# Relative-position bias table: how the per-head bias line is laid out, staged through DRAM and read by the attention scores

A Trainium2 kernel in Tile, reviewed for correctness before it was run.

## The reference

~~~python
import math
import jax, jax.numpy as jnp
from jax import lax
import numpy as np
D_MODEL = 1024
BATCH = 1
SEQ = 512
DEPTH = 1
MIX_WIDTH = D_MODEL
POOL_WIDTH = MIX_WIDTH // 2
POOL_WINDOWS = (2, 4, 8, 16)
POOL_GROUPS = len(POOL_WINDOWS)
POOL_CH = POOL_WIDTH // POOL_GROUPS
ATTN_WIDTH = MIX_WIDTH - POOL_WIDTH
HEAD_DIM = 64
ATTN_HEADS = ATTN_WIDTH // HEAD_DIM
IN_COLS = POOL_WIDTH + 3 * ATTN_WIDTH
BLOCK = 256
TOP_K_BLOCKS = 3
QCHUNK = 64
NUM_BUCKETS = 32
MAX_DISTANCE = 1024
D_FF = 4 * D_MODEL
PLE_DIM = 256
EPS = 1e-6
NEG = -1e30
kernel_name = "hybrid_pool_moba_layer"
def rmsnorm(x, g):
    xf = x.astype(jnp.float32)
    y = xf * lax.rsqrt(jnp.mean(xf * xf, axis=-1, keepdims=True) + EPS)
    return (y * g.astype(jnp.float32)).astype(x.dtype)
def t5_bucket(rel):
    n = jnp.maximum(rel, 0)
    max_exact = NUM_BUCKETS // 2
    nf = jnp.maximum(n, 1).astype(jnp.float32)
    large = max_exact + (jnp.log(nf / max_exact) / math.log(MAX_DISTANCE / max_exact)
                         * (NUM_BUCKETS - max_exact)).astype(jnp.int32)
    large = jnp.minimum(large, NUM_BUCKETS - 1)
    return jnp.where(n < max_exact, n, large)
def pool_mixer(u, w_pool, scale):
    B, S, _ = u.shape
    ug = u.astype(jnp.float32).reshape(B, S, POOL_GROUPS, POOL_CH)
    c = jnp.pad(jnp.cumsum(ug, axis=1), ((0, 0), (1, 0), (0, 0), (0, 0)))
    t = jnp.arange(S)
    outs = []
    for g, w in enumerate(POOL_WINDOWS):
        cg = c[:, :, g]
        lagged = jnp.pad(cg, ((0, 0), (w, 0), (0, 0)))[:, 1:S + 1]
        cnt = jnp.minimum(t + 1, w).astype(jnp.float32)[None, :, None]
        outs.append((cg[:, 1:] - lagged) / cnt - ug[:, :, g])
    d = jnp.stack(outs, axis=2)
    y = jnp.einsum('bsgc,gcd->bsgd', d, w_pool.astype(jnp.float32))
    return (y.reshape(B, S, POOL_WIDTH) * scale.astype(jnp.float32)).astype(u.dtype)
def moba_attention(q, k, v, rel_bias):
    B, S, H, Dh = q.shape
    nb = -(-S // BLOCK)
    sp = nb * BLOCK
    pad = ((0, 0), (0, sp - S), (0, 0), (0, 0))
    q, k, v = [jnp.pad(a, pad).transpose(0, 2, 1, 3) for a in (q, k, v)]
    kb = k.reshape(B, H, nb, BLOCK, Dh)
    vb = v.reshape(B, H, nb, BLOCK, Dh)
    kbar = jnp.mean(kb.astype(jnp.float32), axis=3)
    pos = jnp.arange(sp)
    qblk = pos // BLOCK
    ksel = min(TOP_K_BLOCKS, nb)
    bscore = jnp.einsum('bhsd,bhnd->bhsn', q.astype(jnp.float32), kbar)
    past = jnp.arange(nb)[None, :] < qblk[:, None]
    bscore = jnp.where(past[None, None], bscore, NEG)
    _, idx = lax.top_k(bscore, ksel)
    valid = jnp.arange(ksel)[None, :] < qblk[:, None]
    tab = rel_bias.T.astype(jnp.float32)
    scale = HEAD_DIM ** -0.5
    bi = jnp.arange(B)[:, None, None, None]
    hi = jnp.arange(H)[None, :, None, None]
    hi5 = jnp.arange(H)[None, :, None, None, None]
    def chunk(ci):
        s0 = ci * QCHUNK
        qc = lax.dynamic_slice_in_dim(q, s0, QCHUNK, axis=2)
        ic = lax.dynamic_slice_in_dim(idx, s0, QCHUNK, axis=2)
        vc = lax.dynamic_slice_in_dim(valid, s0, QCHUNK, axis=0)
        qpos = s0 + jnp.arange(QCHUNK)
        kg = kb[bi, hi, ic]
        vg = vb[bi, hi, ic]
        kpos_sel = ic[..., None] * BLOCK + jnp.arange(BLOCK)
        bias_sel = tab[hi5, t5_bucket(qpos[None, None, :, None, None] - kpos_sel)]
        l_sel = jnp.einsum('bhqd,bhqjkd->bhqjk', qc, kg).astype(jnp.float32) * scale + bias_sel
        l_sel = jnp.where(vc[None, None, :, :, None], l_sel, NEG)
        ob0 = (s0 // BLOCK) * BLOCK
        ko = lax.dynamic_slice_in_dim(k, ob0, BLOCK, axis=2)
        vo = lax.dynamic_slice_in_dim(v, ob0, BLOCK, axis=2)
        rel_own = qpos[:, None] - (ob0 + jnp.arange(BLOCK))[None, :]
        bias_own = tab[:, t5_bucket(rel_own)]
        l_own = jnp.einsum('bhqd,bhkd->bhqk', qc, ko).astype(jnp.float32) * scale + bias_own[None]
        l_own = jnp.where((rel_own >= 0)[None, None], l_own, NEG)
        logits = jnp.concatenate([l_sel.reshape(B, H, QCHUNK, ksel * BLOCK), l_own], axis=-1)
        pr = jax.nn.softmax(logits, axis=-1).astype(v.dtype)
        p_sel = pr[..., :ksel * BLOCK].reshape(B, H, QCHUNK, ksel, BLOCK)
        p_own = pr[..., ksel * BLOCK:]
        return (jnp.einsum('bhqjk,bhqjkd->bhqd', p_sel, vg)
                + jnp.einsum('bhqk,bhkd->bhqd', p_own, vo))
    outs = lax.map(chunk, jnp.arange(sp // QCHUNK))
    out = outs.transpose(1, 2, 0, 3, 4).reshape(B, H, sp, Dh)[:, :, :S]
    return out.transpose(0, 2, 1, 3)
def setup_inputs(seed: int = 0) -> dict:
    key = jax.random.key(seed)
    ks = jax.random.split(key, 16)
    f32 = jnp.float32
    nrm = lambda k, shape, fan: jax.random.normal(k, shape, f32) * (fan ** -0.5)
    gain = lambda k: 1.0 + 0.02 * jax.random.normal(k, (DEPTH, D_MODEL), f32)
    return {
        "x": jax.random.normal(ks[0], (BATCH, SEQ, D_MODEL), f32),
        "p": jax.random.normal(ks[1], (DEPTH, BATCH, SEQ, PLE_DIM), f32),
        "w_in": nrm(ks[2], (DEPTH, D_MODEL, IN_COLS), D_MODEL),
        "w_pool": nrm(ks[3], (DEPTH, POOL_GROUPS, POOL_CH, POOL_CH), POOL_CH),
        "pool_scale": 1.0 + 0.02 * jax.random.normal(ks[4], (DEPTH, POOL_WIDTH), f32),
        "w_out": nrm(ks[5], (DEPTH, MIX_WIDTH, D_MODEL), MIX_WIDTH),
        "rel_bias": 0.5 * jax.random.normal(ks[6], (NUM_BUCKETS, ATTN_HEADS), f32),
        "g_mix_pre": gain(ks[7]),
        "g_mix_post": gain(ks[8]),
        "g_mlp_pre": gain(ks[9]),
        "g_mlp_post": gain(ks[10]),
        "w_up": nrm(ks[11], (DEPTH, D_MODEL, D_FF), D_MODEL),
        "w_down": nrm(ks[12], (DEPTH, D_FF, D_MODEL), D_FF),
        "w_ple_proj": nrm(ks[13], (DEPTH, PLE_DIM, D_MODEL), PLE_DIM),
        "w_ple_gate": nrm(ks[14], (DEPTH, D_MODEL, D_MODEL), D_MODEL),
    }
def reference(x, p, w_in, w_pool, pool_scale, w_out, rel_bias, g_mix_pre, g_mix_post,
              g_mlp_pre, g_mlp_post, w_up, w_down, w_ple_proj, w_ple_gate):
    B, S, _ = x.shape
    h = x
    for i in range(DEPTH):
        a = rmsnorm(h, g_mix_pre[i])
        z = a @ w_in[i]
        z_pool = z[..., :POOL_WIDTH]
        q = z[..., POOL_WIDTH:POOL_WIDTH + ATTN_WIDTH].reshape(B, S, ATTN_HEADS, HEAD_DIM)
        k = z[..., POOL_WIDTH + ATTN_WIDTH:POOL_WIDTH + 2 * ATTN_WIDTH].reshape(B, S, ATTN_HEADS, HEAD_DIM)
        v = z[..., POOL_WIDTH + 2 * ATTN_WIDTH:].reshape(B, S, ATTN_HEADS, HEAD_DIM)
        y_pool = pool_mixer(z_pool, w_pool[i], pool_scale[i])
        y_attn = moba_attention(q, k, v, rel_bias).reshape(B, S, ATTN_WIDTH)
        mix = jnp.concatenate([y_pool, y_attn.astype(y_pool.dtype)], axis=-1) @ w_out[i]
        h = h + rmsnorm(mix, g_mix_post[i])
        m = rmsnorm(h, g_mlp_pre[i])
        f = jnp.square(jax.nn.relu(m @ w_up[i])) @ w_down[i]
        h = h + rmsnorm(f, g_mlp_post[i])
        h = h + jax.nn.sigmoid(h @ w_ple_gate[i]) * (p[i] @ w_ple_proj[i])
    return h
_first_inputs = setup_inputs
def setup_inputs(seed=0):
    import zlib
    import numpy as np
    out = dict(_first_inputs(seed))
    spreads = {}
    factors = {'pool_scale': 4.091,
     'g_mix_pre': 3.852,
     'g_mix_post': 4.154,
     'g_mlp_pre': 4.442,
     'g_mlp_post': 5.272}
    for name, (base, spread) in spreads.items():
        noise = np.random.default_rng([zlib.crc32(name.encode()), seed]).standard_normal(out[name].shape)
        drawn = base * np.exp(spread * noise) if base else spread * noise
        out[name] = __import__('jax').numpy.asarray(drawn.astype(out[name].dtype))
    for name, factor in factors.items():
        out[name] = (out[name] * factor).astype(out[name].dtype)
    return out
_drawn_inputs = setup_inputs
def setup_inputs(seed=0):
    import zlib
    import numpy as np
    out = dict(_drawn_inputs(seed))
    spreads = {}
    factors = {'pool_scale': 2.805,
     'g_mix_post': 7.561,
     'g_mlp_pre': 24.722,
     'g_mlp_post': 41.384,
     'rel_bias': 4.977,
     'w_ple_gate': 21.648,
     'p': 5.963,
     'w_ple_proj': 5.944}
    for name, (base, spread) in spreads.items():
        noise = np.random.default_rng([zlib.crc32(name.encode()), seed]).standard_normal(out[name].shape)
        drawn = base * np.exp(spread * noise) if base else spread * noise
        out[name] = __import__('jax').numpy.asarray(drawn.astype(out[name].dtype))
    for name, factor in factors.items():
        out[name] = (out[name] * factor).astype(out[name].dtype)
    return out
~~~

## The kernel before

This version passed the check below.

~~~python
import math
from contextlib import ExitStack
import concourse.bass as bass
import concourse.tile as tile
from concourse import mybir
from concourse.masks import make_identity
from concourse._compat import with_exitstack
F32 = mybir.dt.float32
F32R = mybir.dt.float32r
AF = mybir.ActivationFunctionType
ALU = mybir.AluOpType
P = 128
NB = 32
MAX_DIST = 1024
EPS = 1e-6
NEG = -1e30
BIG = 3.0e38
UD = 1024
RAW = 3
SLOTS = 4
MORE = 2
NCH = 4
AHEAD = 5
def bucket_starts(n):
    exact = NB // 2
    starts = list(range(exact))
    for i in range(NB - exact):
        starts.append(math.ceil(exact * (MAX_DIST / exact) ** (i / (NB - exact)) - 1e-9))
    return [s for s in starts if s < n]
@with_exitstack
def hybrid_layer(ctx: ExitStack, tc: tile.TileContext, x, p, w_in, w_pool, pool_scale, w_out,
                 rel_bias, g_mix_pre, g_mix_post, g_mlp_pre, g_mlp_post, w_up, w_down,
                 w_ple_proj, w_ple_gate, out):
    nc = tc.nc
    S, D = x.shape[1], x.shape[2]
    H = rel_bias.shape[1]
    FF = w_up.shape[2]
    PW = pool_scale.shape[1]
    AW = D - PW
    DH = AW // H
    NT, ND = S // P, D // P
    NG = w_pool.shape[1]
    PLE = p.shape[3]
    NPK = PLE // P
    HALF = D // 2
    FC = FF // NCH // P
    LO, HI = slice(0, HALF), slice(HALF, D)
    x2, p2, out2 = x[0], p[0, 0], out[0]
    w_in, w_pool, w_out = w_in[0], w_pool[0], w_out[0]
    w_up, w_down = w_up[0], w_down[0]
    w_ple_proj, w_ple_gate = w_ple_proj[0], w_ple_gate[0]
    const = ctx.enter_context(tc.tile_pool(name="const", bufs=1))
    small = ctx.enter_context(tc.tile_pool(name="small", bufs=8))
    wts = ctx.enter_context(tc.tile_pool(name="wts", bufs=1))
    act = ctx.enter_context(tc.tile_pool(name="act", bufs=1))
    ps = ctx.enter_context(tc.tile_pool(name="ps", bufs=1, space=bass.MemoryType.PSUM))
    def psum(tag, bufs, shape=(P, 512)):
        return ps.tile(list(shape), F32, tag=tag, bufs=bufs, name=f"ps_{tag}")
    def one():
        return psum("one", 3)
    def four():
        return psum("four", 3)
    def f32(ap):
        return ap.bitcast(F32)
    units, groups, loaded = [], {}, {}
    def rows(group, w, k0, nk, c0, cols, order=None):
        per = UD // cols
        for k in order or range(0, nk, per):
            src = w[(k0 + k) * P:(k0 + k + per) * P, c0:c0 + cols]
            groups.setdefault(group, []).append(len(units))
            units.append((src.rearrange("(k q) c -> q k c", q=P), per, k))
    qc, kc, vc = PW, PW + AW, PW + 2 * AW
    rows("e0", w_ple_proj, 0, NPK, 0, 512)
    rows("v", w_in, 0, ND, vc, 512)
    fill = [["q1", "k1<"], ["k1>", "p3"], ["q2", "k2<"], ["k2>", "p2"], ["q3", "k3<"],
            ["k3>", "p1"], ["p0"], []]
    for name in ["q0", "k0"] + [n for n in sum(fill, []) if n[-1] != ">"]:
        base = {"q": qc, "k": kc, "p": 0}[name[0]]
        rows(name[:2], w_in, 0, ND, base + int(name[1]) * P, P)
    for hf in range(2):
        rows(f"o{hf}", w_out, 0, ND, hf * HALF, 512, (2, 4, 0, 6))
    rows("e1", w_ple_proj, 0, NPK, HALF, 512)
    for c in range(NCH):
        for f in range(FC):
            rows(f"u{c}_{f}", w_up, 0, ND, (c * FC + f) * P, P)
        for hf in range(2):
            rows(f"d{c}_{hf}", w_down, c * FC, FC, hf * HALF, 512)
    for hf in range(2):
        rows(f"s{hf}", w_ple_gate, 0, ND, hf * HALF, 512)
    by_pool = set(range(1, groups["u0_0"][0] + AHEAD + 3)) - set(groups["v"][1::2])
    def split(dst_hi, dst_lo, src, lo=None):
        nc.scalar.copy(dst_hi, src)
        return (lo or nc.vector).tensor_tensor(dst_lo, src, f32(dst_hi), op=ALU.subtract)
    free = [(wts, s) for s in range(SLOTS)]
    nxt, landed, made = [0], {}, {}
    def load():
        while free and nxt[0] < len(units):
            i = nxt[0]
            nxt[0] += 1
            pool, s = free.pop(0)
            src, n, _ = units[i]
            raw = wts.tile([P, UD], F32, tag="raw", bufs=RAW, name="raw")
            hi = pool.tile([P, UD], F32R, tag=f"wh{s}", bufs=1, name=f"wh{s}")
            lo = pool.tile([P, UD], F32R, tag=f"wl{s}", bufs=1, name=f"wl{s}")
            raw_k = raw.rearrange("q (k c) -> q k c", k=n)
            parts = 1 if i else n
            for part in range(parts):
                k = slice(part * n // parts, (part + 1) * n // parts)
                landed[i] = nc.sync.dma_start(raw_k[:, k, :], src[:, k, :]).ins
            for part in range(parts):
                c = slice(part * UD // parts, (part + 1) * UD // parts)
                made[i] = split(hi[:, c], lo[:, c], raw[:, c],
                                nc.gpsimd if i in by_pool else nc.vector).ins
            loaded[i] = [t.rearrange("q (k c) -> q k c", k=n) for t in (hi, lo)] + [(pool, s)]
    def done(u):
        free.append(loaded.pop(u)[2])
        load()
    def three(o, sh, sl, mh, ml, start, stop):
        nc.tensor.matmul(o, sh, mh, start=start, stop=False)
        nc.tensor.matmul(o, sh, ml, start=False, stop=False)
        nc.tensor.matmul(o, sl, mh, start=False, stop=stop)
    def features(group, ah, al, o, c=slice(0, None), last=True):
        (u,) = groups[group]
        wh, wl, _ = loaded[u]
        for k in range(ND):
            three(o, wh[:, k, :], wl[:, k, :], ah[:, k, c], al[:, k, c], k == 0, k == ND - 1)
        if last:
            done(u)
    def tokens(group, ah, al, ts, os, last, c=slice(0, None)):
        us = groups[group]
        for u in us:
            wh, wl, _ = loaded[u]
            _, n, k = units[u]
            for t, o in zip(ts, os):
                col = slice(t * P, (t + 1) * P)
                for j in range(n):
                    three(o, ah[:, k + j, col], al[:, k + j, col], wh[:, j, c], wl[:, j, c],
                          u == us[0] and j == 0, u == us[-1] and j == n - 1)
            if last:
                done(u)
    ident = const.tile([P, P], F32, name="ident")
    make_identity(nc, ident)
    eps = const.tile([P, 1], F32, name="eps")
    nc.vector.memset(eps, EPS)
    def table(f, after):
        t = small.tile([P, 1], F32, tag="table", bufs=2, name="table")
        nc.scalar.activation(t, after, f)
    def spread(pool, g, name):
        t = pool.tile([P, D], F32, name=name)
        src = bass.AP(tensor=g.tensor, offset=g.offset, ap=[[0, P], [1, D]])
        nc.sync.dma_start(t, src)
        return t
    isd = 1.0 / math.sqrt(D)
    def mean_square(acc, src, junk):
        nc.scalar.activation(junk, src, AF.Square, scale=isd, accum_out=acc)
    def rstd(ms, more):
        s = small.tile([P, 1], F32, name="rs_s")
        nc.scalar.activation(s, ms, AF.Sqrt, bias=more)
        v = small.tile([P, 1], F32, name="rs_v")
        nc.vector.tensor_add(v, ms, more)
        r = small.tile([P, 1], F32, name="rs_r")
        nc.vector.reciprocal(r, s)
        e = small.tile([P, 1], F32, name="rs_e")
        nc.vector.scalar_tensor_tensor(e, r, v, r, op0=ALU.mult, op1=ALU.mult)
        nc.vector.tensor_scalar(e, e, -0.5, 1.5, op0=ALU.mult, op1=ALU.add)
        o = small.tile([P, 1], F32, name="rs_o")
        nc.vector.tensor_mul(o, r, e)
        return o
    def to_features(src, dst_h, dst_l, t, b0, b1):
        for b in range(b0, b1, 4):
            tp = psum("tp", 2, (P, 4, P))
            for k in range(4):
                turned = nc.tensor.transpose(
                    tp[:, k, :], src[:, (b - b0 + k) * P:(b - b0 + k + 1) * P], ident)
            c = slice(t * P, (t + 1) * P)
            split(dst_h[:, b:b + 4, c], dst_l[:, b:b + 4, c], tp)
        return turned.ins
    keep = ctx.enter_context(tc.tile_pool(name="keep", bufs=1))
    pp = [keep.tile([P, NT, HALF], F32, name="pp0")]
    pT_h = keep.tile([P, NPK, S], F32R, name="pT_h")
    pT_l = keep.tile([P, NPK, S], F32R, name="pT_l")
    aT_h = act.tile([P, ND, S], F32R, tag="aTh", name="aT_h")
    aT_l = act.tile([P, ND, S], F32R, tag="aTl", name="aT_l")
    xt = x2.rearrange("(t q) d -> t q d", q=P)
    ypool = tc.alloc_tile_pool(name="ypool", bufs=1, side="right", reuse_waits="tile")
    Yh = ypool.tile([P, ND, S], F32R, name="Yh")
    Yl = ypool.tile([P, ND, S], F32R, name="Yl")
    begin = tc.alloc_tile_pool(name="begin", bufs=1, side="right", reuse_waits="tile")
    p_sb = begin.tile([P, NT, PLE], F32, name="p_sb")
    for k in range(NPK):
        c = slice(k * P, (k + 1) * P)
        nc.sync.dma_start(p_sb[:, :, c], p2[:, c].rearrange("(t q) c -> q t c", q=P))
    table(AF.Sqrt, eps)
    xs = [begin.tile([P, D], F32, name=f"x{t}") for t in range(NT)]
    held = free[1:]
    del free[1:]
    load()
    nc.sync.dma_start(xs[0], xt[0])
    gpre = spread(begin, g_mix_pre, "gpre")
    for k in range(NPK):
        tp = psum("tp", 2, (P, 4, P))
        for t in range(NT):
            nc.tensor.transpose(tp[:, t, :], p_sb[:, t, k * P:(k + 1) * P], ident)
        split(pT_h[:, k, :], pT_l[:, k, :], tp.rearrange("q t c -> q (t c)"))
    nc.sync.dma_start(xs[1], xt[1])
    free.extend(held)
    load()
    with tc.issue_after(landed[groups["v"][2]]):
        for t in range(2, NT):
            nc.sync.dma_start(xs[t], xt[t])
    for t in range(NT):
        ms = small.tile([P, 1], F32, name="ms")
        an = begin.tile([P, D], F32, tag="an", bufs=2, name="an")
        mean_square(ms, xs[t], an)
        r = rstd(ms, eps)
        for hf in range(2):
            c = slice(hf * HALF, (hf + 1) * HALF)
            nc.vector.scalar_tensor_tensor(an[:, c], xs[t][:, c], r, gpre[:, c],
                                           op0=ALU.mult, op1=ALU.mult)
            to_features(an[:, c], aT_h, aT_l, t, 4 * hf, 4 * hf + 4)
    def embed(hf, bank, ts):
        for t in ts:
            o = bank()
            tokens(f"e{hf}", pT_h, pT_l, [t], [o], t == NT - 1)
            (nc.scalar.copy if hf else nc.vector.tensor_copy)(pp[hf][:, t, :], o)
    embed(0, four, range(NT))
    table(AF.Exp, r)
    begin.release()
    with (tc.tile_pool(name="att", bufs=1, side="right", reuse_waits="tile") as att,
          tc.tile_pool(name="heads", bufs=1, side="right", reuse_waits="tile") as heads):
        vs = att.tile([P, NT, H, 2, DH], F32R, name="vs")
        for t in range(NT):
            o = four()
            tokens("v", aT_h, aT_l, [t], [o], t == NT - 1)
            split(vs[:, t, :, 0, :], vs[:, t, :, 1, :], o.rearrange("q (h d) -> q h d", h=H))
        W = S + P
        tab = const.tile([H, NB], F32, name="tab")
        nc.sync.dma_start(tab, rel_bias.rearrange("b h -> h b"))
        line = heads.tile([H, W], F32, name="line")
        starts = bucket_starts(S)
        with tc.issue_after(made[groups["v"][2]]):
            for b, s0 in enumerate(starts):
                e = starts[b + 1] if b + 1 < len(starts) else S
                nc.gpsimd.tensor_copy(line[:, S - e:S - s0], tab[:, b:b + 1].to_broadcast([H, e - s0]))
            nc.gpsimd.memset(line[:, S:], NEG)
        lines = []
        for h in range(0, H, 2):
            rep = tc.dram_tile([2, P, W], F32, name=f"lines{h}")
            nc.sync.dma_start(rep, line[h:h + 2, None, :].to_broadcast([2, P, W]))
            lines.append(rep)
        def bias_tile(h):
            t = heads.tile([P, S], F32, tag="T", bufs=2, name="T")
            rep = lines[h // 2]
            off = rep.offset + (h % 2) * P * W + P - 1
            nc.sync.dma_start(t, bass.AP(tensor=rep.tensor, offset=off, ap=[[W - 1, P], [1, S]]))
            return t
        prow = const.tile([NG, P], F32, name="prow")
        nc.sync.dma_start(prow, pool_scale[0].rearrange("(g c) -> g c", c=P))
        wp = att.tile([P, NG, P], F32, tag="S3", bufs=2, name="wp")
        nc.sync.dma_start(wp, w_pool.rearrange("g c d -> c g d"))
        wph = heads.tile([P, NG, P], F32R, name="wph")
        wpl = heads.tile([P, NG, P], F32R, name="wpl")
        split(wph, wpl, wp)
        psc = const.tile([P, NG], F32, name="psc")
        tpp = psum("tp", 2)
        nc.tensor.transpose(tpp[:, :NG], prow, ident[:NG, :NG])
        nc.vector.tensor_copy(psc, tpp[:, :NG])
        PAD = 16
        cnt = const.tile([P, PAD], F32, name="cnt")
        nc.gpsimd.iota(cnt, pattern=[[1, PAD]], base=1, channel_multiplier=0,
                       allow_small_or_imprecise_dtypes=True)
        rc = const.tile([P, PAD], F32, name="rc")
        nc.vector.reciprocal(rc, cnt)
        def pool_group(g):
            w = 2 << g
            o = one()
            features(f"p{g}", aT_h, aT_l, o)
            u = heads.tile([P, PAD + S], F32, tag="pu", bufs=1, name="pu")
            nc.gpsimd.memset(u[:, :PAD], 0.0)
            nc.scalar.copy(u[:, PAD:], o)
            cur, s = u, 1
            while s < w:
                nxt = heads.tile([P, PAD + S], F32, tag="pw", bufs=2, name="pw")
                nc.gpsimd.memset(nxt[:, :PAD], 0.0)
                nc.gpsimd.tensor_tensor(nxt[:, PAD:], cur[:, PAD:], cur[:, PAD - s:PAD - s + S],
                                        op=ALU.add)
                cur, s = nxt, 2 * s
            m = w - 1
            e = small.tile([P, PAD], F32, name="edge", bufs=2)
            nc.vector.tensor_mul(e[:, :m], cur[:, PAD:PAD + m], rc[:, :m])
            nc.vector.tensor_sub(e[:, :m], e[:, :m], u[:, PAD:PAD + m])
            d = u[:, PAD:]
            nc.vector.scalar_tensor_tensor(d, cur[:, PAD:], 1.0 / w, d, op0=ALU.mult,
                                           op1=ALU.subtract)
            nc.vector.tensor_copy(d[:, :m], e[:, :m])
            dh = heads.tile([P, S], F32R, tag="dh", bufs=1, name="dh")
            dl = heads.tile([P, S], F32R, tag="dl", bufs=1, name="dl")
            split(dh, dl, d)
            return g, dh, dl
        def pool_out(g, dh, dl):
            o = one()
            three(o, wph[:, g, :], wpl[:, g, :], dh, dl, True, True)
            nc.scalar.activation(Yh[:, g, :], o, AF.Copy, scale=psc[:, g:g + 1])
            nc.vector.scalar_tensor_tensor(Yl[:, g, :], o, psc[:, g:g + 1], f32(Yh[:, g, :]),
                                           op0=ALU.mult, op1=ALU.subtract)
        scale = DH ** -0.5
        half = [slice(0, DH), slice(DH, P)]
        qs, ks, kl = {}, {}, {}
        begun = {}
        def project(name):
            j, part, name = int(name[1]), name[2:], name[:2]
            o = begun.pop(name) if part == ">" else one()
            if part == "<":
                begun[name] = o
                features(name, aT_h, aT_l, o[:, :S // 2], slice(0, S // 2), False)
                return
            c = slice(S // 2 if part else 0, S)
            features(name, aT_h, aT_l, o[:, c], c)
            if name[0] == "q":
                for i in range(2):
                    a, b = half[i], half[1 - i]
                    t = heads.tile([P, S], F32R, tag="qs", bufs=3, name="qs")
                    nc.scalar.activation(t[a], o[a], AF.Copy, scale=scale)
                    nc.vector.scalar_tensor_tensor(t[b], o[a], scale, f32(t[a]), op0=ALU.mult,
                                                   op1=ALU.subtract)
                    qs[2 * j + i] = t
            else:
                lo = heads.tile([P, S], F32R, tag="kl", bufs=2, name="kl")
                for i in range(2):
                    a, b = half[i], half[1 - i]
                    t = heads.tile([P, S], F32R, tag="ks", bufs=3, name="ks")
                    split(t[a], lo[a], o[a])
                    nc.scalar.copy(t[b], o[a])
                    ks[2 * j + i] = t
                kl[j] = lo
        def scores(h, T):
            r = half[h % 2]
            q, k, lo = qs[h], ks[h], kl[h // 2]
            probs = []
            for t in range(NT):
                w = (t + 1) * P
                wide = max(w, 2 * P)
                c = slice(t * P, (t + 1) * P)
                o = four()
                nc.tensor.matmul(o[:, :wide], q[:, c], k[:, :wide], start=True, stop=False)
                nc.tensor.matmul(o[:, :wide], q[r, c], lo[r, :wide], start=False, stop=True)
                st = small.tile([P, 4], F32, name="st", bufs=10)
                a = att.tile([P, w], F32, tag=f"S{t}", bufs=2, name="a")
                lag = S - w
                nc.vector.tensor_tensor_reduce(a, o[:, :w], T[:, lag:lag + w], -1.0, BIG,
                                               ALU.add, ALU.min, st[:, 0:1])
                nc.scalar.activation(a, a, AF.Exp, bias=st[:, 0:1], scale=-1.0,
                                     accum_out=st[:, 1:2])
                nc.vector.reciprocal(st[:, 2:3], st[:, 1:2])
                nc.vector.tensor_scalar(a, a, st[:, 2:3], None, op0=ALU.mult)
                probs.append(a)
            return probs
        STEP = S - P
        LEN = STEP * (NT - 1) + S
        def turn(probs):
            ph = att.tile([P, LEN], F32R, tag="ph", bufs=1, name="ph")
            pl = att.tile([P, LEN], F32R, tag="pl", bufs=1, name="pl")
            z = slice(STEP * (NT - 1) + S - 2 * P, STEP * (NT - 1) + S - P)
            nc.gpsimd.memset(f32(ph[:, z]), 0.0)
            nc.gpsimd.memset(f32(pl[:, z]), 0.0)
            for t in range(NT):
                tp = psum("tp", 2, (P, 4, P))
                for k in range(t + 1):
                    nc.tensor.transpose(tp[:, k, :], probs[t][:, k * P:(k + 1) * P], ident)
                dst = [bass.AP(tensor=a.tensor, offset=a.offset + t * P,
                               ap=[list(a.ap[0]), [STEP, t + 1], [1, P]]) for a in (ph, pl)]
                split(*dst, tp[:, :t + 1, :])
            return ph, pl
        pair = []
        def values(h, ph, pl):
            o = one()
            for k in range(NT):
                q0 = min(k * P, S - 2 * P)
                v = vs[:, k, h, :, :].rearrange("q a d -> q (a d)")
                c = slice(STEP * k + q0, STEP * k + S)
                nc.tensor.matmul(o[:, q0:], v, ph[:, c], start=k == 0, stop=False)
                nc.tensor.matmul(o[:, q0:], v, pl[:, c], start=False, stop=k == NT - 1)
            r, j = half[h % 2], NG + h // 2
            if h % 2 == 0:
                pair[:] = [att.tile([P, S], F32, tag="y", bufs=1, name="y")]
            y = pair[0]
            nc.scalar.copy(y[r], o[half[1]])
            nc.vector.tensor_add(y[r], y[r], o[half[0]])
            if h % 2:
                split(Yh[:, j, :], Yl[:, j, :], y)
        project("q0")
        project("k0")
        pend, pooled = None, []
        T = bias_tile(0)
        for h in range(H):
            probs = scores(h, T)
            if h + 1 < H:
                T = bias_tile(h + 1)
            before = len(pooled)
            for name in fill[h]:
                if name[0] == "p":
                    pooled.append(pool_group(int(name[1])))
                else:
                    project(name)
            if pend is not None:
                values(*pend)
            pend = (h, *turn(probs))
            for _ in range(before):
                pool_out(*pooled.pop(0))
        values(*pend)
    wmore = ctx.enter_context(tc.tile_pool(name="wmore", bufs=1, reuse_waits="tile"))
    free.extend((wmore, SLOTS + s) for s in range(MORE))
    load()
    mlp = ctx.enter_context(tc.tile_pool(name="mlp", bufs=1, reuse_waits="tile"))
    mid = tc.alloc_tile_pool(name="mid", bufs=1, reuse_waits="tile")
    h_sb = mlp.tile([P, NT, D], F32, name="h_sb")
    pp.append(mlp.tile([P, NT, HALF], F32, name="pp1"))
    gpost, gmlp = spread(mid, g_mix_post, "gpost"), spread(mid, g_mlp_pre, "gmlp")
    for t in range(NT):
        nc.sync.dma_start(h_sb[:, t, :], xt[t])
    table(AF.Sqrt, probs[NT - 1][:, 0:1])
    def junk(n):
        return mlp.tile([P, n], F32, tag="rq", bufs=4, name="junk")
    ts = list(range(NT))
    ms0 = [small.tile([P, 1], F32, name="ms0") for _ in ts]
    mg = [mid.tile([P, D], F32, name=f"mg{t}") for t in ts]
    os = [four(), four(), four(), one()]
    tokens("o0", Yh, Yl, ts, os, True)
    for t in ts:
        mean_square(ms0[t], os[t], junk(HALF))
        nc.vector.tensor_scalar(ms0[t], ms0[t], EPS, None, op0=ALU.add)
        nc.vector.tensor_mul(mg[t][:, LO], os[t], gpost[:, LO])
    mT_h = act.tile([P, ND, S], F32R, tag="aTh", name="mT_h")
    mT_l = act.tile([P, ND, S], F32R, tag="aTl", name="mT_l")
    for t in ts:
        o = four() if t else one()
        tokens("o1", Yh, Yl, [t], [o], t == NT - 1)
        with tc.high_priority():
            ms = small.tile([P, 1], F32, name="ms")
            mean_square(ms, o, junk(HALF))
            m, h = mg[t], h_sb[:, t, :]
            nc.vector.tensor_mul(m[:, HI], o, gpost[:, HI])
            r = rstd(ms, ms0[t])
            nc.vector.scalar_tensor_tensor(h, m, r, h, op0=ALU.mult, op1=ALU.add)
            ms = small.tile([P, 1], F32, name="ms")
            mean_square(ms, h, m)
            r = rstd(ms, eps)
            for hf in range(2):
                c = slice(hf * HALF, (hf + 1) * HALF)
                nc.vector.scalar_tensor_tensor(m[:, c], h[:, c], r, gmlp[:, c], op0=ALU.mult,
                                               op1=ALU.mult)
                turned = to_features(m[:, c], mT_h, mT_l, t, 4 * hf, 4 * hf + 4)
        if t == 1:
            first_half = turned
    embed(1, one, ts[:2])
    with tc.issue_after(first_half):
        embed(1, one, ts[2:])
    mid.release()
    ypool.release()
    late = ctx.enter_context(tc.tile_pool(name="late", bufs=1, side="right", reuse_waits="tile"))
    end = ctx.enter_context(tc.tile_pool(name="end", bufs=1, reuse_waits="tile"))
    facc = end.tile([P, NT, D], F32, name="facc")
    gfin = spread(end, g_mlp_post, "gfin")
    fs = [small.tile([P, 2], F32, name="fs") for _ in ts]
    def up(c, f, fh, fl, cols=slice(0, S), last=True):
        n = cols.stop - cols.start
        o = one()[:, :n]
        features(f"u{c}_{f}", mT_h, mT_l, o, cols, last)
        r = mlp.tile([P, n], F32, tag="rq", bufs=4, name="r")
        q = mlp.tile([P, n], F32, tag="rq", bufs=4, name="q")
        nc.scalar.activation(r, o, AF.Relu)
        nc.vector.tensor_mul(q, r, r)
        split(fh[:, f, cols], fl[:, f, cols], q)
    for c in range(NCH):
        if c == 1:
            table(AF.Sigmoid, facc[:, 0, 0:1])
        fh = late.tile([P, FC, S], F32R, tag="fh", bufs=1, name="fh")
        fl = late.tile([P, FC, S], F32R, tag="fl", bufs=1, name="fl")
        ahead = AHEAD if c == 0 else 0
        for f in range(ahead):
            up(c, f, fh, fl, slice(0, S // 2), False)
        for f in range(FC):
            up(c, f, fh, fl, slice(S // 2 if f < ahead else 0, S))
        for hf in range(2):
            cc = slice(hf * HALF, (hf + 1) * HALF)
            if c < NCH - 1:
                os = [four(), four(), four(), one()]
                tokens(f"d{c}_{hf}", fh, fl, ts, os, True)
                for t in ts:
                    if c == 0:
                        nc.scalar.copy(facc[:, t, cc], os[t])
                    else:
                        nc.vector.tensor_add(facc[:, t, cc], facc[:, t, cc], os[t])
                continue
            if hf == 0:
                hT_h = act.tile([P, ND, S], F32R, tag="aTh", name="hT_h")
                hT_l = act.tile([P, ND, S], F32R, tag="aTl", name="hT_l")
            for t in ts:
                o = four()
                tokens(f"d{c}_{hf}", fh, fl, [t], [o], t == NT - 1)
                with tc.high_priority():
                    d, h = facc[:, t, :], h_sb[:, t, :]
                    nc.vector.tensor_add(d[:, cc], d[:, cc], o)
                    mean_square(fs[t][:, hf:hf + 1], d[:, cc], junk(HALF))
                    nc.vector.tensor_mul(d[:, cc], d[:, cc], gfin[:, cc])
                    if hf == 0:
                        nc.vector.tensor_scalar(fs[t][:, 0:1], fs[t][:, 0:1], EPS, None, op0=ALU.add)
                        continue
                    r = rstd(fs[t][:, 1:2], fs[t][:, 0:1])
                    for b in range(2):
                        bb = slice(b * HALF, (b + 1) * HALF)
                        nc.vector.scalar_tensor_tensor(h[:, bb], d[:, bb], r, h[:, bb],
                                                       op0=ALU.mult, op1=ALU.add)
                        to_features(h[:, bb], hT_h, hT_l, t, 4 * b, 4 * b + 4)
    ot = out2.rearrange("(t q) d -> t q d", q=P)
    for hf in range(2):
        for t in ts:
            tail = hf == 1 and t == NT - 1
            for c0, n in ((0, HALF // 2), (HALF // 2, HALF // 2)) if tail else ((0, HALF),):
                cc = slice(hf * HALF + c0, hf * HALF + c0 + n)
                o = four()[:, :n]
                tokens(f"s{hf}", hT_h, hT_l, [t], [o], t == NT - 1 and c0 + n == HALF,
                       slice(c0, c0 + n))
                g = mlp.tile([P, n], F32, tag="rq", bufs=4, name="g")
                nc.scalar.activation(g, o, AF.Sigmoid)
                nc.vector.tensor_mul(g, g, pp[hf][:, t, c0:c0 + n])
                nc.vector.tensor_add(g, g, h_sb[:, t, cc])
                nc.sync.dma_start(ot[t][:, cc], g)
_INS = ['x', 'p', 'w_in', 'w_pool', 'pool_scale', 'w_out', 'rel_bias', 'g_mix_pre', 'g_mix_post',
        'g_mlp_pre', 'g_mlp_post', 'w_up', 'w_down', 'w_ple_proj', 'w_ple_gate']
_OUTS = [((1, 512, 1024), 'float32')]
def kernel(**inputs):
    import numpy as _np
    import concourse.bacc as _bacc
    import concourse.tile as _tile
    from concourse import mybir as _mybir
    from concourse.bass_utils import run_bass_kernel_spmd as _run
    nc = _bacc.Bacc("TRN2", target_bir_lowering=False, num_devices=1)
    arrays, args = {}, []
    for name in _INS:
        a = _np.ascontiguousarray(inputs[name])
        arrays[f"in_{name}_dram"] = a
        args.append(nc.dram_tensor(f"in_{name}_dram", a.shape, _mybir.dt.from_np(a.dtype), kind="ExternalInput").ap())
    for i, (shape, dtype) in enumerate(_OUTS):
        dt = _mybir.dt.from_np(_np.dtype(dtype))
        args.append(nc.dram_tensor(f"out_{i}_dram", shape, dt, kind="ExternalOutput").ap())
    with _tile.TileContext(nc, schedule_with_timeline_sim=True) as tc:
        hybrid_layer(tc, *args)
    r = _run(nc, [arrays], core_ids=[0])
    got = tuple(r.results[0][f"out_{i}_dram"] for i in range(len(_OUTS)))
    return got[0]
~~~

## The change

The relative bias depends only on query position minus key position, so one line of 640 values per head holds everything the score tiles need. The line is now stored in order of rising distance, with the masked part in front, and written to DRAM once as `[H, W]` instead of 128 times per head. Each head's tile `T` is loaded with overlapping rows that each start one element later. The score step reads a prefix of `T` back to front so that the distance falls as the key index rises. This removes about 2.6 MB of DRAM writes and leaves the logits the same.

~~~diff
--- before.py
+++ after.py
@@ -238,23 +238,22 @@
         nc.sync.dma_start(tab, rel_bias.rearrange("b h -> h b"))
         line = heads.tile([H, W], F32, name="line")
         starts = bucket_starts(S)
         with tc.issue_after(made[groups["v"][2]]):
+            nc.gpsimd.memset(line[:, :P], NEG)
             for b, s0 in enumerate(starts):
                 e = starts[b + 1] if b + 1 < len(starts) else S
-                nc.gpsimd.tensor_copy(line[:, S - e:S - s0], tab[:, b:b + 1].to_broadcast([H, e - s0]))
-            nc.gpsimd.memset(line[:, S:], NEG)
-        lines = []
-        for h in range(0, H, 2):
-            rep = tc.dram_tile([2, P, W], F32, name=f"lines{h}")
-            nc.sync.dma_start(rep, line[h:h + 2, None, :].to_broadcast([2, P, W]))
-            lines.append(rep)
+                nc.gpsimd.tensor_copy(line[:, P + s0:P + e],
+                                      tab[:, b:b + 1].to_broadcast([H, e - s0]))
+        lines = tc.dram_tile([H, W], F32, name="lines")
+        nc.sync.dma_start(lines, line)
         def bias_tile(h):
             t = heads.tile([P, S], F32, tag="T", bufs=2, name="T")
-            rep = lines[h // 2]
-            off = rep.offset + (h % 2) * P * W + P - 1
-            nc.sync.dma_start(t, bass.AP(tensor=rep.tensor, offset=off, ap=[[W - 1, P], [1, S]]))
+            off = lines.offset + h * W + 1
+            nc.sync.dma_start(t, bass.AP(tensor=lines.tensor, offset=off, ap=[[1, P], [1, S]]))
             return t
+        def backwards(t, n):
+            return bass.AP(tensor=t.tensor, offset=t.offset + n - 1, ap=[list(t.ap[0]), [-1, n]])
         prow = const.tile([NG, P], F32, name="prow")
         nc.sync.dma_start(prow, pool_scale[0].rearrange("(g c) -> g c", c=P))
         wp = att.tile([P, NG, P], F32, tag="S3", bufs=2, name="wp")
         nc.sync.dma_start(wp, w_pool.rearrange("g c d -> c g d"))
@@ -345,10 +344,9 @@
                 nc.tensor.matmul(o[:, :wide], q[:, c], k[:, :wide], start=True, stop=False)
                 nc.tensor.matmul(o[:, :wide], q[r, c], lo[r, :wide], start=False, stop=True)
                 st = small.tile([P, 4], F32, name="st", bufs=10)
                 a = att.tile([P, w], F32, tag=f"S{t}", bufs=2, name="a")
-                lag = S - w
-                nc.vector.tensor_tensor_reduce(a, o[:, :w], T[:, lag:lag + w], -1.0, BIG,
+                nc.vector.tensor_tensor_reduce(a, o[:, :w], backwards(T, w), -1.0, BIG,
                                                ALU.add, ALU.min, st[:, 0:1])
                 nc.scalar.activation(a, a, AF.Exp, bias=st[:, 0:1], scale=-1.0,
                                      accum_out=st[:, 1:2])
                 nc.vector.reciprocal(st[:, 2:3], st[:, 1:2])
~~~

## The check

The check is the build for the chip, then a run in the instruction-level simulator with its race detector on. The run must end, and the outputs must be finite and agree with the reference within bounds. The ways it can end:

A. it passes
B. a data race: two accesses to the same memory (SBUF, PSUM or DRAM) that nothing orders, a PSUM bank conflict among them
C. a semaphore race: a wait that different increments can meet, or an increment or clear that is not ordered with a wait and can change what the wait sees
D. deadlock or hang: instructions wait on each other for ever, whether the build finds the cycle, the simulator stops, or the run times out
E. NaN or inf turns up in an output or on the way
F. wrong values: finite, but they differ from the reference by more than the check allows
G. a read of memory that was never written or still holds another tile's data, or an access out of bounds
H. the build refuses the kernel: no space, an operand or instruction that the hardware rules do not allow, or a check of the builder such as low-precision accumulation
I. the chip stops the program with an error

## The review, before the run

**Index algebra, old against new.** Here S=512, P=128, W=640 and H=8.

- Before, `line` held distance d at column S-1-d. `T[q, lag+k]` with `lag = S - w` gave distance w-P+q-k, which is t·128+q-k.
- Now `line[:, P + s0:P + e]` puts distance d at column 128+d, and `line[:, :P]` holds NEG for distances -128 to -1.
- `off = lines.offset + h * W + 1` with `ap=[[1, P], [1, S]]` gives `T[q, j] = line[1+q+j]`, so its distance is q+j-127.
- `backwards(T, w)` starts at column w-1 and steps by -1. Element k is `T[q, w-1-k]`, with distance q+w-128-k = t·128+q-k, as before.
- Corner t=0, q=0: k=0 gives distance 0 at column 128. k=127 gives -127 at column 1, which is NEG.
- Corner t=3, q=127, k=0 gives distance 511 at column 639, the last bias column.

**Bounds.** The DRAM read for head h ends at h·640+1+127+511 = h·640+639, the last element of its own row. For h=7 that is 5119 of 5120. The reversed operand covers columns w-1 down to 0, inside the 512-column row, for w=128, 256, 384 and 512. It never steps into another partition.

**Uninitialised bytes.** The memset covers columns 0–127. The bucket copies run from `P + 0` to `P + S`, because the last `e` is S. All 640 columns are written on 8 partitions. `T` is written in full by each DMA.

**Ordering.**
- `line` is written by GpSimd and read by `nc.sync.dma_start(lines, line)`, an ordinary tile dependency.
- `lines` comes from `tc.dram_tile`. The readers name `lines.tensor` in a hand-built pattern, as the passing version did with `rep.tensor`. The write covers the whole tile, so every read overlaps it.
- `T` has `bufs=2`. `bias_tile(h + 1)` comes in the code after `scores(h, T)`, and with two slots the third load waits for the readers of the first. That rotation is unchanged.
- There are no explicit semaphores, so no counts to match.

**Overlapping DMA rows.** Only the source repeats elements; the SBUF destination names each once. The Trainium skill, "DMA: Bandwidth & Descriptors", permits a repeating source. The outer step 1 cannot fold into the inner run of 512. Rows are 2 KiB contiguous runs.

**Negative step on VectorE.** This is the place that deserves the least trust: `ap=[list(t.ap[0]), [-1, n]]`. No earlier operand in the kernel steps backwards.
- The chip side is supported. "VectorE: DVE Perf Modes" in the Trainium skill lists step ±1 as a condition for a packed mode, and "SBUF — State Buffer" reports correct VectorE reads with a backward step of a whole row.
- The software side is not shown. If dependency tracking took the span as starting at offset n-1 and growing upward, it could lose the overlap with the DMA into `T`, which would be a race. A builder bounds check could also refuse the pattern.
- Full-width loads of `T` weaken the first fear: at offset n-1 even the starting element lies inside the written range. Dim 0 still steps exactly one row.

**Engine rules.** In `tensor_tensor_reduce`, `o` is the only PSUM tensor input and `T` the only SBUF one, so the two-input quadrant hazard does not arise. Shapes stay `[128, w]` and dtypes stay fp32.

**Slots and deadlock.** Pool tags, sizes and buffer counts are unchanged. `line` is still first written on GpSimd inside the same `issue_after` block. The sync queue carries less work: one 20 KiB write replaces four of 655 KB. The schedule may shift, but no new cycle appears.

**Numerics.** The same bias values meet the same scores in the same operation. NEG remains finite, and every query row keeps distance 0 unmasked, so the row sum is positive.

Chances: A 0.68, B 0.07, C 0.01, D 0.03, E 0.01, F 0.04, G 0.04, H 0.11, I 0.01.

Forecast: A.

## The result

The version passed the check. It also gave the right result on a Trainium2 chip.

## An earlier try

An earlier version of this change was refused by the build:

~~~text
ValueError: I-581: neuron-cc cannot compile the DMA traced at kernel.py:251. Its source access pattern on lines_485 is [[-1, 128], [1, 512]] ([step, count] in elements, after Bass reshaped it to match the other side), starting at element 127. Dim 0 has a step of -1, and only a later dim may step backwards through DRAM. Issue one DMA for each step of dim 0, or copy in forward order and reorder afterwards (a matmul with a flipped identity reverses the partitions of finite values).
  line 545, in kernel: r = _run(nc, [arrays], core_ids=[0])
~~~

From that version to this one:

~~~diff
--- before.py
+++ after.py
@@ -239,17 +239,20 @@
         line = heads.tile([H, W], F32, name="line")
         starts = bucket_starts(S)
         with tc.issue_after(made[groups["v"][2]]):
+            nc.gpsimd.memset(line[:, :P], NEG)
             for b, s0 in enumerate(starts):
                 e = starts[b + 1] if b + 1 < len(starts) else S
-                nc.gpsimd.tensor_copy(line[:, S - e:S - s0], tab[:, b:b + 1].to_broadcast([H, e - s0]))
-            nc.gpsimd.memset(line[:, S:], NEG)
+                nc.gpsimd.tensor_copy(line[:, P + s0:P + e],
+                                      tab[:, b:b + 1].to_broadcast([H, e - s0]))
         lines = tc.dram_tile([H, W], F32, name="lines")
         nc.sync.dma_start(lines, line)
         def bias_tile(h):
             t = heads.tile([P, S], F32, tag="T", bufs=2, name="T")
-            off = lines.offset + h * W + P - 1
-            nc.sync.dma_start(t, bass.AP(tensor=lines.tensor, offset=off, ap=[[-1, P], [1, S]]))
+            off = lines.offset + h * W + 1
+            nc.sync.dma_start(t, bass.AP(tensor=lines.tensor, offset=off, ap=[[1, P], [1, S]]))
             return t
+        def backwards(t, n):
+            return bass.AP(tensor=t.tensor, offset=t.offset + n - 1, ap=[list(t.ap[0]), [-1, n]])
         prow = const.tile([NG, P], F32, name="prow")
         nc.sync.dma_start(prow, pool_scale[0].rearrange("(g c) -> g c", c=P))
         wp = att.tile([P, NG, P], F32, tag="S3", bufs=2, name="wp")
@@ -342,8 +345,7 @@
                 nc.tensor.matmul(o[:, :wide], q[r, c], lo[r, :wide], start=False, stop=True)
                 st = small.tile([P, 4], F32, name="st", bufs=10)
                 a = att.tile([P, w], F32, tag=f"S{t}", bufs=2, name="a")
-                lag = S - w
-                nc.vector.tensor_tensor_reduce(a, o[:, :w], T[:, lag:lag + w], -1.0, BIG,
+                nc.vector.tensor_tensor_reduce(a, o[:, :w], backwards(T, w), -1.0, BIG,
                                                ALU.add, ALU.min, st[:, 0:1])
                 nc.scalar.activation(a, a, AF.Exp, bias=st[:, 0:1], scale=-1.0,
                                      accum_out=st[:, 1:2])
~~~

## Which parts matter

Each of these was run through the same check:

- the change without its part at lines 349 to 350 (from `lag = S - w`) of the kernel before: gave wrong values ("output 0 (1, 512, 1024): relative error 1.086e-01 (under 2e-2 is asked for); farthest at (0, 0, 766): -510.3159484863281 for 344.55517578125")

## Why

**Where the reversal sits.** Tile `T` needs its window to slide by one element per partition. The kernel before kept distance falling along the line, so the window had to move back one element per partition. It did that with positive steps by writing 128 copies per head and stepping `[W - 1, P]`, which is 639, through them.

The earlier try dropped the copies and stepped -1 in dim 0. The build refused it: "Dim 0 has a step of -1, and only a later dim may step backwards through DRAM."

The version here stores the line with distance rising, so the DMA reads `ap=[[1, P], [1, S]]`. The backward step moves to the VectorE operand, in its last dim: `[-1, n]`. That the build took it and the values agree is shown by the pass.

**The indices.** Distance d is at column 128+d, and `T[q, j]` is `line[1 + q + j]`, so it holds distance q+j-127. `backwards(T, w)` reads column w-1-k for key k, which gives 128t+q-k, the true distance. The highest source element for head 7 is 7·640+1+127+511 = 5119, the last of 5120. All 640 columns of `line` are written, the front 128 with `NEG`.

**The two halves need each other.** With the old score lines kept, `T[:, lag:lag + w]` holds distance q+k+257-128t.

- For t=0 that runs from 257 to 511, so no key is masked, future keys included.
- For t=3 it is q+k-127, so the distance rises with the key where it should fall.

Nothing there is NaN or out of bounds. The run with that part left out gave finite wrong values, with a relative error of 1.086e-01.

**Small slips, by arithmetic; not run.**

- Without the `+ 1`, every distance drops by one. The diagonal is masked, and the first query of t=0 sees only `NEG`.
- With `+ 2`, each query but the last of its 128-row tile sees one future key, and head 7 reads element 5120, past the end.
- With `t.offset + n` instead of `t.offset + n - 1` in `backwards`, w=512 would start at column 512, past the row.

**Ordering.** The write `nc.sync.dma_start(lines, line)` covers the whole DRAM tile, so each head's read overlaps it. The reads name `lines.tensor`, as the old ones named `rep.tensor`. Each load of `T` fills the whole tile, so it overlaps every reversed read of it. `T` has two slots, and the load for `h + 1` comes in the code after `scores(h, T)`. The race detector was on and reported nothing.

**Not settled.** The runs do not show how dependency tracking computes the span of a backward pattern in general. Here all loads cover the full tile, so any span that holds the starting element would meet them. A partly written tile read backwards was not run.

## On a chip

The chip run gave the right result, which closes for this kernel the fp32 read with a step of -1 and the overlapping DRAM source rows. One chip run cannot prove the ordering for all timings: `lines` is written and read back by DMAs on one queue, and the Trainium skill's page "DMA: Bandwidth & Descriptors" says that sharing a queue does not order them, so the result rests on the completion wait for the `lines` tile. The race detector's silence supports that wait.

## The review in hindsight

The forecast was right. What decided it was the index algebra: "Element k is `T[q, w-1-k]`, with distance q+w-128-k = t·128+q-k, as before", backed by both corners and the bound "5119 of 5120". That ties the new line order to the reversed read, which the run with the part left out confirms cannot be split.

The place of least trust, the negative step, was well chosen, though its support was thin. A condition for a faster mode on 16-bit data and a uint16 read stepping back a whole row do not by themselves show that an fp32 operand with a unit backward step builds. The review said that the software side was not shown and kept 0.11 on H.

It checked the DRAM source for repeats, bounds and folding, but did not ask whether step direction matters there. The refusal of the earlier try shows that it does. Both steps are positive in this version, so nothing was lost.

## What to carry to other kernels

When a layout is reversed to save copies, write the value held at each index for the producer, the staging read and the consumer, and check that they compose at both corners; changing the producer and the staging read without the consumer gave finite wrong values here. Then ask which access carries the backward step: the build refused it in dim 0 of a DRAM source and accepted it in the last dim of a VectorE operand. With overlapping windows, compute the last element of the last row against the size of the buffer.
